# A change to a kernel

A Trainium2 kernel in raw Bass. Each change is traced through the code before it is run; then its result is given, and at the end why.

## The inputs

From the reference program:

~~~python
D_MODEL = 1024
BATCH = 1
SEQ = 512
DEPTH = 1
HGRN_KDIM = 128
HGRN_VDIM = 128
HGRN_HEADS = D_MODEL // HGRN_KDIM
HGRN_WIDTH = HGRN_HEADS * HGRN_KDIM
GLA_CHUNK = 64
SG_CHUNK = 128
SG_GROUP_CH = 128
SG_GROUPS = D_MODEL // SG_GROUP_CH
SG_WIDTH = SG_GROUPS * SG_GROUP_CH
IN_SPLITS = (HGRN_WIDTH, HGRN_WIDTH, HGRN_WIDTH, HGRN_WIDTH, HGRN_WIDTH,
             SG_WIDTH, SG_WIDTH, SG_WIDTH, D_MODEL, D_MODEL)
IN_WIDTH = 5 * HGRN_WIDTH + 3 * SG_WIDTH + 2 * D_MODEL
RMS_EPS = 1e-6
LN_EPS = 1e-5
LB_FLOOR = 1e-20
DEPTH_2 = 2
GRID_W = 64
CTX_LEN = 256
N_MIXERS = 2
BLK = 128
WINDOW = 128
ROPE_BASE = 10000.0
EPS = 1e-6
NEG_INF = -1e30
A_HEADS = 16
A_KV_HEADS = 4
A_GROUP = A_HEADS // A_KV_HEADS
A_HEAD_DIM = 64
A_WIDTH = A_HEADS * A_HEAD_DIM
A_KV_WIDTH = A_KV_HEADS * A_HEAD_DIM
A_IN = A_WIDTH + 2 * A_KV_WIDTH + A_WIDTH
B_HEADS = 16
B_NOPE = 64
B_ROPE = 32
B_V = 64
B_Q_RANK = 256
B_KV_RANK = 128
B_WIDTH = B_HEADS * B_V
_drawn_inputs = setup_inputs
def setup_inputs(seed=0):
    out = dict(first_inputs(seed))
    for name, value in second_inputs(seed + 1).items():
        if name != "x":
            out[name + "_2"] = value
    return out
def setup_inputs(seed=0):
    import zlib
    import numpy as np
    out = dict(_drawn_inputs(seed))
    spreads = {}
    factors = {'gnorm_w': 3.68,
     'ln_w': 5.623,
     'ln_b': 8.0,
     'b_s': 3.073,
     'norm_g_0_2': 8.0,
     'ada_b_0_2': 3.962,
     'a_sinks_0_2': 8.0,
     'norm_g_1_2': 8.0,
     'ada_b_1_2': 5.299,
     'b_q_norm_1_2': 8.0,
     'b_kv_norm_1_2': 8.0}
    for name, (base, spread) in spreads.items():
        noise = np.random.default_rng([zlib.crc32(name.encode()), seed]).standard_normal(out[name].shape)
        drawn = base * np.exp(spread * noise) if base else spread * noise
        out[name] = __import__('jax').numpy.asarray(drawn.astype(out[name].dtype))
    for name, factor in factors.items():
        out[name] = (out[name] * factor).astype(out[name].dtype)
    return out
~~~

## The kernel

This version passes the check below. Parts that the changes do not touch are left out, as marked.

~~~python
import concourse.bass as bass
from concourse import mybir
from contextlib import ExitStack
F32 = mybir.dt.float32
F32R = mybir.dt.float32r
U8 = mybir.dt.uint8
ACT = mybir.ActivationFunctionType
ALU = mybir.AluOpType
AX = mybir.AxisListType
P = 128
D = 1024
KT = D // P
S = 512
NT = S // P
C = 256
# ... lines 16 to 18 left out
STRIP = 256
# ... lines 20 to 39 left out
B_QK = B_NOPE + B_ROPE
ALL = C + S
NC = C // P
BLK = 128
NEG_INF = -1e30
EPS = 1e-6
class Phase:
    def __init__(self, before, iters, strips, counted=True):
        self.iters, self.strips = iters, strips
        self.split = [i for i, s in enumerate(strips) if s != "ada"]
        self.n0 = before.n0 + before.iters * len(before.strips) if before else 0
# ... lines 51 to 53 left out
        self.t0 = before.t0 + before.iters * before.per if before else 0
        assert len(strips) % 2 == 0 and len(self.split) % 2 == 0
        self.last = before.strips[-2:] if before else ()
    def n(self, it, s):
        return len(self.strips) * it + (self.n0 + s)
    def k(self, it, s):
        return len(self.split) * it + (self.k0 + sum(i < s for i in self.split))
# ... lines 61 to 74 left out
def block_kernel(nc, t):
    ctx = ExitStack()
    with ctx:
# ... lines 78 to 89 left out
        w_hi = at("w_hi", [P, 2, 2048], F32R, r_w)
        w_lo = at("w_lo", [P, 2, 2048], F32R, r_w + 16 * KB)
# ... lines 92 to 122 left out
        tmp = at("tmp", [P, 4, S], F32, r_tmp)
# ... lines 124 to 197 left out
        b_hi = at("b_hi", [P, KT, S], F32R, r_h)
        b_lo = at("b_lo", [P, KT, S], F32R, r_vs)
# ... lines 200 to 216 left out
        out_tok = at("out_tok", [P, NT, D], F32, r_yb)
        f_g = at("f_g", [P, KT, S], F32, r_s)
        f_sum = at("f_sum", [P, S], F32, r_tmp + 4 * KB)
        x_again = at("x_again", [P, NT, D], F32, r_s)
        x1T = xT
        ones = at("ones", [P, P], F32, region(512))
# ... lines 223 to 234 left out
        def cols(name):
            a, n = ROW[name]
            return vec[:, a:a + n]
# ... lines 238 to 241 left out
        f_inv = at("f_inv", [P, 3, NT], F32, r_lb + 320)
# ... lines 243 to 265 left out
        ps = ctx.enter_context(nc.psum_tensor("ps", [P, 8, S], F32))
# ... lines 267 to 270 left out
        s_lo = sem("s_lo")
        s_proj = sem("s_proj")
# ... lines 273 to 277 left out
        s_free = sem("s_free")
# ... lines 279 to 404 left out
        s_bol = sem("s_bol")
# ... lines 406 to 410 left out
        s_fg = sem("s_fg")
        s_fsq = sem("s_fsq")
        s_fsum = sem("s_fsum")
        s_fstat = sem("s_fstat")
        s_finv = sem("s_finv")
        s_froot = sem("s_froot")
        s_ft = sem("s_ft")
        s_fcp = sem("s_fcp")
        s_fe = [sem("s_fe0"), sem("s_fe1")]
        s_dve = sem("s_dve")
# ... lines 421 to 423 left out
        IN = {n: i * D for i, n in enumerate(
# ... lines 425 to 432 left out
        gates.n0, gates.a0 = heads.n(PAIRS, 0), N_HEAD
        merge = Phase(gates, KT // 2, MERGE_STRIPS)
        outs = Phase(merge, KT // 4, OUT_STRIPS)
        a_q = Phase(outs, 2, ("q", "q"))
        a_kv = Phase(a_q, 1, ("k", "v"))
        a_g = Phase(a_kv, 2, ("g", "g"))
        a_out = Phase(a_g, 2, ("o", "o"))
        b_in = Phase(a_out, 1, ("cq", "kv"))
        b_in.t0 += KT // 2
        b_g = Phase(b_in, 2, ("g", "g"))
        b_v = Phase(b_g, 1, ("v", "v"), counted=False)
# ... lines 444 to 449 stand in the diff
            return 16 * min(n + 1, N_FIRST) + max(0, min(n + 1, N_HEAD) - N_FIRST) + 16 * max(0, n + 1 - N_HEAD)
        def flat(x):
            return x[:, :, :].rearrange("p h s -> p (h s)")
        def quad_blocks(i):
            return list(range(NC)) + (list(range(max(i - 1, NC), min(i + 2, NC + NT))) if i >= NC else [])
        QUADS = [(g, i) for g in range(A_KV) for i in range(NC + NT)]
        BLOCKS = [[(g, b) for b in quad_blocks(i)] for g, i in QUADS]
        FIRST = [sum(len(b) for b in BLOCKS[:x]) for x in range(A_QUADS + 1)]
# ... lines 458 to 481 left out
        def k_of(a, slot, n=STRIP):
            return a[:, slot, 0:KT * n].rearrange("p (k n) -> p k n", k=KT)
# ... lines 484 to 489 left out
        def _(sp):
# ... lines 491 to 493 left out
            sp.dma_start(k_of(raw, 0), w_in[:, :, IN[HEAD_STRIPS[0]]:IN[HEAD_STRIPS[0]] + STRIP]).then_inc(s_raw[0], 32)
            for name in tuple(ROW)[5:]:
                sp.dma_start(vec_rows[ROW[name][0]:sum(ROW[name]), :], vector(name)).then_inc(s_const, 16)
            def load(ph, it, s, src):
                n = ph.n(it, s)
                if s >= 2 or ph.last or not (isinstance(it, int) and it == 0):
# ... lines 500 to 503 left out
                    else:
                        sp.wait_ge(s_lo, ph.k(it, s) - splits + 1)
# ... lines 506 to 509 left out
            def heads_it(it, s0=0):
                for s, kind in list(enumerate(HEAD_STRIPS))[s0:]:
                    if kind == "ada":
                        if it:
                            load(heads, it, s, [(k_of(raw, s % 2), ada_cols(heads.a(it, s)))])
                        continue
                    load(heads, it, s, [(k_of(raw, s % 2), w_in[:, :, it * STRIP + IN[kind]:(it + 1) * STRIP + IN[kind]])])
# ... lines 517 to 527 left out
            for it in range(gates.iters):
                for s in range(2):
                    g = 2 * it + s
                    load(gates, it, s, [(k_of(raw, s)[:, :, h * P:(h + 1) * P],
                                         w_in[:, :, IN[n] + g * P:IN[n] + (g + 1) * P]) for h, n in enumerate(("u", "gb"))])
            def merge_it(it):
                c = it * STRIP
                for s, kind in enumerate(MERGE_STRIPS):
# ... lines 536 to 540 left out
                    if (it, s) in MERGE_LOAD:
# ... lines 542 to 546 left out
                        sp.dma_start(k_of(ada_strip_w, n % 2), ada_cols(n)).then_inc(s_aw[n % 2], 16)
# ... lines 548 to 554 left out
            for it in range(outs.iters):
                for s in range(2):
                    load(outs, it, s, [(k_of(raw, s % 2), w_out[:, :, (2 * it + s) * STRIP:(2 * it + s + 1) * STRIP])])
                    if not (it or s):
                        sp.wait_ge(s_proj, merge.t(merge.iters - 1, MERGE_STRIPS.index("pa")) + 2)
# ... lines 560 to 573 left out
            sp.wait_ge(s_free, a_g.t0)
# ... lines 575 to 601 left out
            for m in range(B_HEADS // 2):
                if m >= 2:
                    sp.wait_ge(s_lo, b_up.k0 + m - 1)
# ... lines 605 to 608 left out
                for h, n0 in ((0, 0), (1, 2 * B_ROPE)):
                    sp.dma_start(dst[:, :, h, n0:n0 + B_NOPE], src[:, :, h, 0:B_NOPE]).then_inc(s_rup[m % 2], 16)
                    for r0 in (B_NOPE - n0, B_QK - n0):
                        sp.dma_start(dst[:, :, h, r0:r0 + B_ROPE], src[:, :, h, B_NOPE:B_QK]).then_inc(s_rup[m % 2], 16)
                if m == 1:
                    sp.wait_ge(s_lo, b_v.k(0, 0) + 1)
# ... lines 615 to 618 left out
            for n in range(NT):
                for h in range(2):
                    sp.wait_ge(s_fe[h], n + 1)
                    sp.dma_start(t["out"][0, n * P:(n + 1) * P, h * S:(h + 1) * S], out_tok[:, n, h * S:(h + 1) * S]).then_inc(s_out, 16)
            sp.wait_ge(s_out, 32 * NT)
        @block.scalar
        def _(act):
            def hi(ph, it, s, used=None, c=slice(0, 2 * D)):
                act.wait_ge(s_raw[s % 2], 16 * ph.n(it, s) + 32 - 16 * (s % 2))
                done = ph.t(it, s) - 2
                if used:
                    act.wait_ge(*used)
                elif not (isinstance(done, int) and done <= 0):
                    act.wait_ge(s_proj, done)
                nc.scalar.activation(w_hi[:, ph.w(s), c], raw[:, s % 2, c], ACT.Copy).then_inc(s_hi, 1)
            act.wait_ge(s_ones, 1)
            nc.scalar.activation(x0_st[:, 2, :], ones[:, 0:NT], ACT.Sqrt).then_inc(s_warm, 1)
# ... lines 636 to 639 left out
            def hi_half(n):
                c = slice(n * D, (n + 1) * D)
                nc.scalar.activation(w_hi[:, 0, c], raw[:, 0, c], ACT.Copy).then_inc((s_hi0, s_hi)[n], 1)
# ... lines 643 to 648 left out
            nc.scalar.activation(x0_st[:, 2, :], x0_st[:, 1, :], ACT.Sqrt).then_inc(s_rs, 1)
            act.wait_ge(s_rs, 1)
            for n in range(2, NT):
                nc.scalar.activation(x_tok[:, n, :], x_tok[:, n, :], ACT.Copy, scale=x0_st[:, 2, n:n + 1]).then_inc(s_xsa, 1)
# ... lines 653 to 656 left out
            for k in range(KT):
                act.wait_ge(s_xt, k + 1)
                nc.scalar.activation(h_hi[:, k, :], ps[:, k, :], ACT.Copy, scale=cols("norm_w")[:, k:k + 1]).then_inc(s_hh, 1)
            def set_up():
                act.wait_ge(s_wst, 1)
                nc.scalar.activation(wsT[:, :, :].rearrange("p g s -> p (g s)"), ps[:, 4:6, :].rearrange("p a s -> p (a s)"), ACT.Copy).then_inc(s_wst, 1)
# ... lines 663 to 665 left out
            def head_tiles(it, first):
                sig = 13 * it
                for s, kind in enumerate(HEAD_STRIPS):
# ... lines 669 to 675 left out
                    for j in range(2):
# ... lines 677 to 679 left out
                        if it == PAIRS - 1 and tt == 8:
                            act.wait_ge(s_ln, 3)
                            nc.scalar.activation(v_rstd[:, :], v_stat[:, :, 1], ACT.Sqrt).then_inc(s_ln, 1)
                        act.wait_ge(s_proj, heads.t(it, s) + j + 1)
# ... lines 684 to 686 left out
                        if kind == "v":
                            nc.scalar.activation(a, bank, ACT.Square).then_inc(s_sig, 1)
# ... lines 689 to 692 left out
                        elif kind in ("ff", "fb"):
                            nc.scalar.activation(a, bank, ACT.Sigmoid)
                            nc.scalar.activation(b, bank, ACT.Sigmoid, scale=-1.0).then_inc(s_sig, 1)
# ... lines 696 to 699 left out
                        if first and tt == 3:
                            act.wait_ge(s_wsum, 1)
                            nc.scalar.activation(ws_sum[:, :, :].rearrange("p g s -> p (g s)"), ps[:, 4:6, :].rearrange("p a s -> p (a s)"),
                                                 ACT.Copy).then_inc(s_wsum, 1)
# ... lines 704 to 717 left out
            def gla_act(g, tt):
                if tt == 0:
                    act.wait_ge(s_ks, g + 1)
                    act.wait_ge(s_y, g + 1)
                    nc.scalar.activation(kb[:, :, :], kb_new[:, :, :], ACT.Copy).then_inc(s_kcopy, 1)
# ... lines 723 to 726 left out
                    nc.scalar.activation(a_diag[:, :, :, :].rearrange("p h n s -> p (h n s)"),
                                         ps[:, 2:4, :].rearrange("p a s -> p (a s)"), ACT.Copy).then_inc(s_gcp_act, 1)
# ... lines 729 to 777 left out
            def merge_act(it):
                for s, kind in enumerate(MERGE_STRIPS):
# ... lines 780 to 792 left out
                    for j in range(2):
                        if kind in ("ma", "mb"):
                            act.wait_ge(s_proj, merge.t(it, s) + j + 1)
                            act.wait_ge(s_free, merge.t(it, s) + j - 1)
                            nc.scalar.activation(tmp[:, 2 * x + j, :], ps[:, j, :], ACT.Sigmoid).then_inc(s_sigm, 1)
            for it in range(0, merge.iters):
                merge_act(it)
            def merged_hi(*tiles):
                for k in tiles:
                    act.wait_ge(s_m, k // 2 + 1)
                    nc.scalar.activation(h_hi[:, k, :], merged[:, k, :], ACT.Copy).then_inc(s_mh, 1)
            act.wait_ge(s_proj, merge.t(merge.iters - 1, merge.split[1]) + 2)
# ... lines 805 to 808 left out
            for k in range(KT):
                act.wait_ge(s_xt, KT + k + 1)
                nc.scalar.activation(xT[:, k, :], ps[:, 2 + k % 4, :], ACT.Copy).then_inc(s_xe, 1)
# ... lines 812 to 815 left out
            for k in range(KT):
                act.wait_ge(s_ct, k + 1)
                nc.scalar.activation(xcT[:, k, :], ps[:, 6 + k % 2, 0:C], ACT.Copy).then_inc(s_ctx, 1)
            act.wait_ge(s_in2, 16)
            for n in range(NC):
                nc.scalar.activation(c_junk[:, :], c_tok[:, n, :], ACT.Square, accum_out=c_st[:, 0, n:n + 1]).then_inc(s_csq, 1)
# ... lines 822 to 824 left out
            def mod_hi(i, k, n, high, layer, o):
                shift = ada[:, 48 * layer + 2 * k + o:48 * layer + 2 * k + o + 1]
                src, scale = tmp[:, 2 + i % 2, 0:n], mods[:, o, k:k + 1]
# ... lines 828 to 832 left out
                nc.scalar.activation(high, src, ACT.Identity, scale=scale, bias=shift).then_inc(s_mhi, 1)
            def x_square(k):
                act.wait_ge(s_free, outs.t0 + k + 1)
                if k >= 3:
                    act.wait_ge(s_xsum, k - 1)
                nc.scalar.activation(tmp[:, k % 2, :] if k else x_sq1[:, :], x1T[:, k, :], ACT.Square).then_inc(s_xsq, 1)
# ... lines 839 to 844 left out
            nc.scalar.activation(c_st[:, 2, :], c_st[:, 1, :], ACT.Sqrt).then_inc(s_croot, 1)
# ... lines 846 to 858 left out
            nc.scalar.activation(x_st[:, 2, :, :], x_st[:, 1, :, :], ACT.Sqrt).then_inc(s_xroot, 1)
# ... lines 860 to 863 left out
            def gate_sig(ph, it, s, j, ctx_):
                act.wait_ge(s_proj, ph.t(it, s) + j + 1)
# ... lines 866 to 871 left out
            def a_stage(g, piece):
                if piece == 0:
                    if g >= 2:
                        act.wait_ge(s_asc, 4 * (NC + NT) * (g - 1))
                    nc.scalar.activation(kh_sk[g][:, :], k_all[:, g, :], ACT.Copy).then_inc(s_akh, 1)
                else:
# ... lines 878 to 880 left out
                    nc.scalar.activation(heads_of[r, :, half, :], q_all[r, 2 * g:2 * g + 2, :], ACT.Copy).then_inc(s_aqh, 1)
            seq = order([a_q, a_kv, a_g, a_out])
            for n, (ph, it, s) in enumerate(seq):
# ... lines 884 to 895 left out
                if ph is a_g:
                    for j in range(2):
                        gate_sig(ph, it, s, j, True)
                        if (it, s, j) == (1, 1, 0):
                            act.wait_ge(s_lo, a_out.k(0, 0) + 1)
# ... lines 901 to 908 left out
            def a_even(x, c):
# ... lines 910 to 912 left out
                nc.scalar.activation(turned_a(x, c)[:, :], ps[:, TURN_A[c % 3], :], ACT.Copy).then_inc(s_aph, 1)
            def a_split(g):
# ... lines 915 to 917 left out
                for k in (2 * g, 2 * g + 1):
                    nc.scalar.activation(a_hi(k), q_all[:, k, :], ACT.Copy).then_inc(s_agh, 1)
# ... lines 920 to 938 left out
            def e_square(k):
                act.wait_ge(s_free, a_out.t0 + k + 1)
# ... lines 941 to 946 left out
            def e_square_ctx(k):
                act.wait_ge(s_free, a_out.t0 + k + KT // 2 + 1)
                act.wait_ge(s_esum, k - 2 if k < 6 else k + 1)
                nc.scalar.activation(e_csq[:, k % 2, :], xcT[:, k, :], ACT.Square).then_inc(s_esq, 1)
# ... lines 951 to 960 left out
            nc.scalar.activation(e_st[:, 2, 0:NT], e_st[:, 1, 0:NT], ACT.Sqrt).then_inc(s_eroot, 1)
            hi(b_in, 0, 0)
            e_square_ctx(5)
            for n, k in enumerate(B_ORDER):
# ... lines 965 to 969 left out
                if n == 6:
                    act.wait_ge(s_proj, b_in.t0)
                if n == 7:
                    act.wait_ge(s_einv, 2)
                    nc.scalar.activation(e_st[:, 2, NT:NT + NC], e_st[:, 1, NT:NT + NC], ACT.Sqrt).then_inc(s_eroot, 1)
                mod_hi(2 * KT + n, k, S, h_hi[:, k, :], 1, 0)
            for j in range(2):
                act.wait_ge(s_free, b_in.t0 + j + 1)
                nc.scalar.activation(q_sq[:, j, :], cq[:, j, :], ACT.Square).then_inc(s_qsq, 1)
# ... lines 979 to 983 left out
            nc.scalar.activation(q_st[:, 2, :], q_st[:, 1, :], ACT.Sqrt).then_inc(s_qroot, 1)
            act.wait_ge(s_free, b_in.t0 + 3)
            nc.scalar.activation(kv_sq[:, :], ckv[:, :], ACT.Square).then_inc(s_kvsq, 1)
            for j in range(2):
                act.wait_ge(s_mt, 4 * KT + j + 1)
                nc.scalar.activation(cq_hi[:, j, :], ps[:, 6 + j, :], ACT.Copy).then_inc(s_mhi, 1)
            hi(b_g, 0, 1)
            act.wait_ge(s_kvinv, 1)
            nc.scalar.activation(kv_st[:, 2, :], kv_st[:, 1, :], ACT.Sqrt).then_inc(s_kvroot, 1)
            def up_hi(m):
# ... lines 994 to 997 left out
                nc.scalar.activation(w_hi[:, m % 2, c], raw[:, m % 2, c], ACT.Copy).then_inc(s_hi, 1)
            seq = order([b_g])
            for n, (ph, it, s) in enumerate(seq):
                if n + 1 == len(seq):
                    hi(b_v, 0, 0, None, slice(0, UP))
                elif n:
                    hi(*seq[n + 1])
# ... lines 1005 to 1008 left out
                if n == 0:
                    act.wait_ge(s_mt, 4 * KT + 3)
                    nc.scalar.activation(ckv_hi[:, :], ps[:, 6:8, :].rearrange("p a s -> p (a s)")[:, 0:ALL], ACT.Copy).then_inc(s_mhi, 1)
            def b_exp(x, u):
                act.wait_ge(s_bmax, 4 * x + u + 1)
                n = 4 * x + u
                nc.scalar.activation(prob_b[n % 8][:, :], prob_b[n % 8][:, :], ACT.Exp, bias=m_neg[:, n:n + 1], scale=-1.0,
                                     accum_out=p_sum[:, n:n + 1]).then_inc(s_bexp, 1)
            def b_copy(c):
# ... lines 1018 to 1021 left out
                nc.scalar.activation(turned_b(x, b)[:, :], ps[:, 4 + c % 2, :], ACT.Copy).then_inc(s_bcp, 1)
            def b_split(j):
# ... lines 1024 to 1026 left out
                nc.scalar.activation(b_hi[:, j, :], g_lat[:, j, :], ACT.Copy).then_inc(s_boh, 1)
            def b_high(m, part):
                if part < 2:
                    act.wait_ge(s_up, 4 * m + part + 1)
                    tk, n = (slice(0, C), C) if part else (slice(C, ALL), S)
                    for h in (2 * m, 2 * m + 1):
                        r = nope_rows(h)
                        last = nc.scalar.activation(k_bh[h % 4][r, tk], ps[r, up_bank(m, part), 0:n], ACT.Copy)
                    last.then_inc(s_kbh, 1)
                else:
                    h = 2 * m + part - 2
                    act.wait_ge(s_upe, 4 * m + part + 1 if m else 2 * part - 3)
                    nc.scalar.activation(q_bh[h % 4][:, :], raw_query(h)[:, :], ACT.Copy).then_inc(s_qbh, 1)
            def v_odd(nv):
                act.wait_ge(s_vp, nv + 1)
                nc.scalar.activation(vb[:, nv % B_KEYS, nv // B_KEYS * S:(nv // B_KEYS + 1) * S], ps[:, 2 + nv % 4, :],
                                     ACT.Copy).then_inc(s_vba, 1)
            hi(b_v, 0, 1, (s_proj, b_v.t0), slice(0, UP))
            v_odd(1)
            v_odd(3)
            act.wait_ge(s_free, b_v.t0 - 1)
            for h in range(2):
                nc.scalar.activation(k_bh[h][rope_rows(h), :], k_bh[2][slice(B_NOPE, P), :].bitcast(F32), ACT.Copy)
# ... lines 1050 to 1058 left out
            for x in range(B_QUADS + 1):
# ... lines 1060 to 1066 left out
                        b_high(x // 2 + 1, 2 * (x % 2) + (b > 0))
                if x < B_QUADS:
                    b_exp(x, 3)
                if x % 2 and x + 3 < B_QUADS:
                    up_hi((x + 3) // 2)
                if x % 2 and x >= 3:
                    b_split((x - 3) // 2)
                if x == B_QUADS - 2:
                    hi(b_out, 0, 0, (s_bsc, 4 * (B_QUADS - 2)))
# ... lines 1076 to 1099 stand in the diff
                pool.wait_ge(s_hi, (ph.k(it, s) if k is None else k) + 1)
                for a in range(c.start, c.stop, S):
                    p = slice(a, min(a + S, c.stop))
                    last = nc.gpsimd.tensor_tensor(w_lo[:, ph.w(s), p], raw[:, s % 2, p], w_hi[:, ph.w(s), p].bitcast(F32),
                                                   ALU.subtract)
                last.then_inc(s_lo, 1)
            nc.gpsimd.memset(cT[:, :], 0.0).then_inc(s_czero, 1)
            nc.gpsimd.memset(ones[:, :], 1.0).then_inc(s_ones, 1)
            for n in range(2):
                c = slice(n * D, (n + 1) * D)
                pool.wait_ge((s_hi0, s_hi)[n], 1)
                nc.gpsimd.tensor_tensor(w_lo[:, 0, c], raw[:, 0, c], w_hi[:, 0, c].bitcast(F32),
                                        ALU.subtract).then_inc((s_lo0, s_lo)[n], 1)
# ... lines 1113 to 1119 left out
            def split_y(g):
                pool.wait_ge(s_ybh, g + 1)
                nc.gpsimd.tensor_tensor(yb_lo[:, g, :], tmp[:, 3, :], yb_hi[:, g, :].bitcast(F32), ALU.subtract).then_inc(s_ybl, 1)
# ... lines 1123 to 1134 left out
            for it in range(0, merge.iters):
                for x, s in enumerate(merge.split[1:]):
# ... lines 1137 to 1222 left out
            def b_split(j):
                pool.wait_ge(s_boh, j + 1)
                nc.gpsimd.tensor_tensor(b_lo[:, j, :], g_lat[:, j, :], b_hi[:, j, :].bitcast(F32), ALU.subtract).then_inc(s_bol, 1)
# ... lines 1226 to 1250 left out
        def _(dve):
            v = nc.vector
            chain = {"n": 0}
            def link(ins):
                chain["n"] = chain["n"] + 1
                ins.then_inc(s_dve, 1)
                dve.wait_ge(s_dve, chain["n"])
# ... lines 1258 to 1260 left out
            v.reciprocal(x0_st[:, 1, :], x0_st[:, 1, :]).then_inc(s_ms, 1)
# ... lines 1262 to 1326 left out
            def gla_norm(g):
# ... lines 1328 to 1330 left out
                v.reciprocal(g_ms[:, 1, :], g_ms[:, 0, :]).then_inc(s_gms, 1)
            def gla_out(g):
                dve.wait_ge(s_gla, 13 * g + 13)
                gate = y_a[:, bass.ds(2 * g, 2), :]
                v.scalar_tensor_tensor(kb[:, :, :], ps[:, 4:6, :], cols("gnorm_w"), gate, ALU.mult, ALU.mult).then_inc(s_gcp_dve, 1)
# ... lines 1336 to 1338 left out
            def norm_v():
# ... lines 1340 to 1345 left out
                v.reciprocal(v_stat[:, :, 1], v_rstd[:, :]).then_inc(s_ln, 1)
# ... lines 1347 to 1625 left out
            st = ps[:, 2, 4 * NT:6 * NT].rearrange("p (n a) -> p n a", a=2)
# ... lines 1627 to 1646 left out
            for it in range(a_q.iters):
                for s in range(2):
                    for j in range(2):
                        m = 4 * it + 2 * s + j
                        dve.wait_ge(s_proj, a_q.t(it, s) + j + 1)
# ... lines 1652 to 1656 left out
            for j in range(2):
                dve.wait_ge(s_proj, a_kv.t(0, 0) + j + 1)
# ... lines 1659 to 1661 left out
                v.tensor_copy(tmp[:, 2 * j, 0:C], ps[:, 2 * j + 1, 0:C]).then_inc(s_kk, 1)
                dve.wait_ge(s_kk, j + 1)
                dve.sem_inc(s_free, 1)
            for j in range(2):
                dve.wait_ge(s_proj, a_kv.t(0, 1) + j + 1)
# ... lines 1667 to 1710 left out
            def a_inverse(x):
                u = 4 * x
                dve.wait_ge(s_asums, x + 1)
                v.reciprocal(r_inv[:, u:u + 4], r_inv[:, u:u + 4]).then_inc(s_ainv, 1)
# ... lines 1715 to 1724 left out
            dve.wait_ge(s_free, a_out.t0)
# ... lines 1726 to 1757 left out
            def add_lat(k):
                dve.wait_ge(s_proj, a_out.t0 + k + 1)
                return v.scalar_tensor_tensor(x1T[:, k, :], ps[:, 2 * (k % 2), :], ada_a[:, 2, k, 0:1], x1T[:, k, :], ALU.mult, ALU.add)
            def add_ctx(k):
                dve.wait_ge(s_proj, a_out.t0 + k + 1 + (KT // 2 if k >= KT // 2 else 0))
                return v.scalar_tensor_tensor(xcT[:, k, :], ps[:, 2 * (k % 2) + 1, 0:C], ada_a[:, 2, k, 1:2], xcT[:, k, :],
                                              ALU.mult, ALU.add)
            def e_inverse(c, n0, n):
                st = ps[:, 5, c + 2 * n:c + 3 * n]
                link(v.tensor_reduce(st, ps[:, 5, c:c + 2 * n].rearrange("p (a c) -> p c a", a=2), AX.X, ALU.add))
                link(v.tensor_scalar(st, st, 1.0 / D, EPS, ALU.mult, ALU.add))
                v.reciprocal(e_st[:, 1, n0:n0 + n], st).then_inc(s_einv, 1)
            for k in range(KT):
# ... lines 1771 to 1776 left out
                if k == 3:
                    ada_b = modulation(1, "norm_g_1_2")
# ... lines 1779 to 1801 left out
            for j in range(2):
                dve.wait_ge(s_proj, b_in.t0 + j + 1)
# ... lines 1804 to 1806 left out
            st = ps[:, 4, 2 * NT:3 * NT]
            link(v.tensor_reduce(st, ps[:, 4, 0:2 * NT].rearrange("p (a c) -> p c a", a=2), AX.X, ALU.add))
            link(v.tensor_scalar(st, st, 1.0 / B_QR, EPS, ALU.mult, ALU.add))
            v.reciprocal(q_st[:, 1, :], st).then_inc(s_qinv, 1)
            dve.wait_ge(s_proj, b_in.t0 + 3)
            v.tensor_copy(ckv[:, C:ALL], ps[:, 2, :])
            v.tensor_copy(ckv[:, 0:C], ps[:, 0, 0:C]).then_inc(s_free, 1)
            dve.wait_ge(s_proj, b_in.t0 + 4)
# ... lines 1815 to 1823 left out
            st = ps[:, 5, NT + NC:2 * (NT + NC)]
            link(v.tensor_scalar(st, ps[:, 5, 0:NT + NC], 1.0 / B_KVR, EPS, ALU.mult, ALU.add))
            v.reciprocal(kv_st[:, 1, :], st).then_inc(s_kvinv, 1)
# ... lines 1827 to 1894 left out
            def b_max(x, u):
# ... lines 1896 to 1900 left out
                v.tensor_tensor_reduce(out=prob_b[n % 8][:, :], in0=src, in1=no_mask[:, 0:1].to_broadcast([P, ALL]),
                                       scale=-float(B_QK) ** -0.5, scalar=-NEG_INF, op0=ALU.add, op1=ALU.min,
                                       accum_out=m_neg[:, n:n + 1]).then_inc(s_bmax, 1)
            def b_inverse(x):
                dve.wait_ge(s_bexp, 4 * x + 4)
                v.reciprocal(r_inv[:, 4 * x:4 * x + 4], p_sum[:, 4 * x:4 * x + 4]).then_inc(s_binv, 1)
# ... lines 1907 to 1914 left out
            for x in range(B_QUADS + 2):
                for u in range(4):
                    if x < B_QUADS:
                        b_max(x, u)
                    if x == 0 and u < 3:
                        key_rope((3, 2, 3)[u], u > 0)
                    if u == 1 and x >= 2:
                        b_done(x - 2)
                    if u == 1 and 1 <= x <= B_QUADS:
# ... lines 1924 to 1949 stand in the diff
            pe.wait_ge(s_ones, 1)
            pe.wait_ge(s_sq, 1)
            for n in range(20):
                mm(ps[:, 6, 0:P], ones[:, :], ones[:, :], start=True, stop=True)
            pe.wait_ge(s_const, N_CONST)
            nc.tensor.transpose(ps[:, 7, P:P + 2 * GCH], ln_rows[0:2 * GCH, :], ident[0:2 * GCH, 0:2 * GCH])
            nc.tensor.transpose(ps[:, 7, 0:VROWS], vec_rows[0:VROWS, :], ident[0:VROWS, 0:VROWS]).then_inc(s_vt, 1)
            for a in range(2):
                pe.wait_ge(s_xsd, a + 1)
# ... lines 1959 to 1971 left out
            def first_tile():
                pe.wait_ge(s_ones, 1)
                pe.wait_ge(s_lo0, 1)
                wh, wl = k_of(w_hi, 0), k_of(w_lo, 0)
                for k in range(KT):
                    if k == KT // 2:
                        pe.wait_ge(s_lo, 1)
                    pe.wait_ge(s_hl, k + 1)
                    mm(ps[:, 0, :], wh[:, k, 0:P], h_hi[:, k, :], start=(k == 0), stop=False)
                    mm(ps[:, 0, :], wh[:, k, 0:P], h_lo[:, k, :], start=False, stop=False)
                    last = mm(ps[:, 0, :], wl[:, k, 0:P], h_hi[:, k, :], start=False, stop=(k == KT - 1))
                last.then_inc(s_proj, 1)
            def weight_sums():
                pe.wait_ge(s_wst, 2)
                for a in range(2):
                    last = mm(ps[:, 4 + a, :], ones[:, :], wsT[:, 4 * a:4 * a + 4, :].rearrange("p g s -> p (g s)"), start=True, stop=True)
                last.then_inc(s_wsum, 1)
            def project(ph, it, s, j, tok, xh=h_hi, xl=h_lo, ready=None):
                pe.wait_ge(s_lo, ph.k(it, s) + 1)
                t0 = ph.t(it, s) + j
                if not (isinstance(t0, int) and t0 < 2):
                    pe.wait_ge(s_free, t0 - 1)
                wh, wl = k_of(w_hi, ph.w(s)), k_of(w_lo, ph.w(s))
                if tok:
                    for n in range(2):
                        tk = slice((2 * j + n) * P, (2 * j + n + 1) * P)
                        out = ps[:, j, n * STRIP:(n + 1) * STRIP]
                        for k in range(KT):
                            mm(out, h_hi[:, k, tk], wh[:, k, :], start=(k == 0), stop=False)
                            mm(out, h_hi[:, k, tk], wl[:, k, :], start=False, stop=False)
                            last = mm(out, h_lo[:, k, tk], wh[:, k, :], start=False, stop=(k == KT - 1))
                else:
                    c = slice(j * P, (j + 1) * P)
                    for k in range(KT):
                        if ready:
                            pe.wait_ge(ready[0], ready[1] + k + 1)
                        mm(ps[:, j, :], wh[:, k, c], xh[:, k, :], start=(k == 0), stop=False)
                        mm(ps[:, j, :], wh[:, k, c], xl[:, k, :], start=False, stop=False)
                        last = mm(ps[:, j, :], wl[:, k, c], xh[:, k, :], start=False, stop=(k == KT - 1))
                last.then_inc(s_proj, 1)
            def ada_strip(ph, it, s, bank):
# ... lines 2013 to 2015 left out
                w = k_of(raw, s % 2)
# ... lines 2017 to 2192 left out
            def project2(ph, it, s, j, lat, ctx_, c, kt=KT, k_n=STRIP, ready=None):
                pe.wait_ge(s_lo, ph.k(it, s) + 1)
                pe.wait_ge(s_free, ph.t(it, s) + j - 1)
                wh, wl = k_of(w_hi, s % 2, k_n), k_of(w_lo, s % 2, k_n)
# ... lines 2197 to 2203 left out
                last.then_inc(s_proj, 1)
# ... lines 2205 to 2210 left out
            def weigh3(out, ph, s, c, x, k, kt=KT, k_n=STRIP):
                wh, wl = k_of(w_hi, s % 2, k_n), k_of(w_lo, s % 2, k_n)
# ... lines 2213 to 2218 left out
            pe.wait_ge(s_lo, a_q.k(0, 0) + 1)
            pe.wait_ge(s_mlo, KT)
            pe.wait_ge(s_free, outs.t0 + KT)
# ... lines 2222 to 2238 left out
            for j in range(2):
# ... lines 2240 to 2242 left out
                last.then_inc(s_proj, 1)
# ... lines 2244 to 2248 left out
            for j in range(2):
                pe.wait_ge(s_lo, a_kv.k(0, 1) + 1)
                pe.wait_ge(s_free, a_kv.t(0, 1) + j - 1)
                wh, wl = k_of(w_hi, 1), k_of(w_lo, 1)
# ... lines 2253 to 2260 left out
                last.then_inc(s_proj, 1)
            both(a_g)
            def a_scores(x, h):
# ... lines 2264 to 2270 left out
                else:
                    pe.wait_ge(s_free, a_out.t0 - 1 + u)
# ... lines 2273 to 2323 left out
            for it in range(2):
                for s in range(2):
                    for j in range(2):
                        pe.wait_ge(s_lo, a_out.k(it, s) + 1)
                        pe.wait_ge(s_free, a_out.t(it, s) + j - 1)
                        wh, wl, c = k_of(w_hi, s), k_of(w_lo, s), slice(j * P, (j + 1) * P)
# ... lines 2330 to 2338 left out
                        last.then_inc(s_proj, 1)
            def out_ctx(m):
                s, j = m // 2 % 2, m % 2
                if m >= 6:
                    pe.wait_ge(s_free, a_out.t0 + m + KT // 2 - 1)
                wh, wl, c = k_of(w_hi, s), k_of(w_lo, s), slice(j * P, (j + 1) * P)
# ... lines 2345 to 2350 left out
                last.then_inc(s_proj, 1)
# ... lines 2352 to 2359 left out
            e_stat(NT, tmp[:, (KT - 1) % 2, :], NT).then_inc(s_estat, 1)
# ... lines 2361 to 2365 left out
            pe.wait_ge(s_lo, b_in.k(0, 0) + 1)
            pe.wait_ge(s_free, b_in.t0 - 1)
            for n, k in enumerate(B_ORDER):
                pe.wait_ge(s_mlo, 2 * KT + n + 1)
                for j in range(2):
                    o, wh, wl, c = ps[:, j, :], k_of(w_hi, 0), k_of(w_lo, 0), half(j)
# ... lines 2372 to 2374 left out
                    if n == KT - 1:
                        last.then_inc(s_proj, 1)
# ... lines 2377 to 2384 left out
            pe.wait_ge(s_free, b_in.t0)
            pe.wait_ge(s_lo, b_in.k(0, 1) + 1)
# ... lines 2387 to 2395 left out
            for j in range(2):
                pe.wait_ge(s_free, b_in.t0 + j + 1)
                for k in range(KT):
                    last = weigh3(ps[:, j, 0:C], b_in, 1, half(j, B_ROPE), HC, k, k_n=B_KVR + B_ROPE)
                last.then_inc(s_proj, 1)
# ... lines 2401 to 2419 left out
            def up(m, part):
                s, j = m % 2, part % 2
                bank = ps[:, up_bank(m, part), :]
                if part == 0:
                    pe.wait_ge(s_lo, (b_up.k0 + m if m else b_v.k(0, 1)) + 1)
                if m:
                    pe.wait_ge(s_upe, 4 * m + part)
                elif part == 2:
                    pe.wait_ge(s_free, b_v.t0)
                if part >= 2:
                    for k in range(2):
# ... lines 2431 to 2433 left out
                        last = mm(bank, w_lo[:, s, c], cq_hi[:, k, :], start=False, stop=(k == 1))
                else:
# ... lines 2436 to 2438 left out
                    mm(o, w_hi[:, s, c], ckv_hi[:, tk], start=True, stop=False)
                    mm(o, w_hi[:, s, c], ckv_lo[:, tk], start=False, stop=False)
                    last = mm(o, w_lo[:, s, c], ckv_hi[:, tk], start=False, stop=True)
                last.then_inc(s_up, 1)
            for nv in range(2 * B_KEYS):
# ... lines 2444 to 2447 left out
                if i == 0:
                    pe.wait_ge(s_lo, (b_up.k0 if s else b_v.k(0, 0)) + 1)
# ... lines 2450 to 2453 left out
                mm(out, ckv_hi[:, tk], v_cols(w_hi, s), start=True, stop=False)
                mm(out, ckv_hi[:, tk], v_cols(w_lo, s), start=False, stop=False)
                mm(out, ckv_lo[:, tk], v_cols(w_hi, s), start=False, stop=True).then_inc(s_vp, 1)
# ... lines 2457 to 2505 left out
            for x in range(B_QUADS + 1):
# ... lines 2507 to 2511 left out
                        up(x // 2 + 1, 2 * (x % 2) + (b > 0))
                    if b < 4 and x < B_QUADS:
                        b_scores(x, 2 + b // 2)
                if x < B_QUADS - 1:
                    b_scores(x + 1, 0)
                    b_scores(x + 1, 1)
                if x:
                    for b in range(B_KEYS):
# ... lines 2520 to 2548 stand in the diff
    i = np.arange(P)
    masks = np.zeros((7, P, P), np.float32)
    for l in range(7):
        b = 2 ** l
        masks[l] = (i[:, None] // (2 * b) == i[None, :] // (2 * b)) & (i[:, None] // b != i[None, :] // b)
    row, col = np.arange(S) // 64, np.arange(S) % 64
    def rotary(dim, heads, ahead=0):
        nf = dim // 4
# ... lines 2557 to 2560 left out
        cos = np.concatenate([np.ones((ahead, S), np.float32), np.cos(ang).T])
# ... lines 2562 to 2572 left out
OUT_SHAPE = (1, S, D)
# ... lines 2574 to 2588 left out
~~~

## The check

Each version is built for the chip and then run in the instruction-level simulator with its race detector on. The run must end, and the outputs must be finite and agree with the reference within bounds. A version can fail by a data race, a semaphore race, a deadlock, NaN or inf, wrong values, a read of memory that it has not written, or a refusal by the build. The simulator fills memory that was never written with NaN and refuses most reads of bytes that still belong to an earlier tile. The race detector takes semaphore waits and drains, with what follows from them, as order. Queue order serves between TensorE's matmuls and transposes, except in the row-tile case below; on another engine it does not order a compute instruction's write after an earlier compute instruction's read, whatever the distance. It also counts as data races, when nothing orders them, two engines on one PSUM bank and 32-partition quadrant, reads included; two matmuls from different row tiles of one tiling mode into one bank and quadrant; and two Pool instructions in which different Q7 cores both read or both write the same 16 partitions, the cores being counted from each operand's start partition. A wait on an engine's compute instruction covers its earlier compute instructions. Most reads of SBUF or PSUM bytes last written under another tensor's name are refused, padding included.

## Change 1, to the kernel above

~~~diff
--- before.py
+++ after.py
@@ -444,6 +444,8 @@
         b_up = Phase(b_v, B_HEADS // 4, ("up", "up"), counted=False)
         b_out = Phase(b_up, 2, ("o", "o"))
         b_out.n0 -= B_HEADS // 2
+        LAST = [(k, slice(0, S)) for k in range(KT - 2)]
+        LAST += [(k, slice(h * C, (h + 1) * C)) for h in range(2) for k in (KT - 2, KT - 1)]
         def evacuated(n):
             return n + 2 * (n >= N_HEAD)
         def ada_count(n):
@@ -1076,24 +1078,29 @@
             hi(b_out, 0, 1, (s_bsc, 4 * B_QUADS))
             b_split(KT - 1)
             nc.scalar.activation(f_inv[:, 0, :], ones[:, 0:NT], ACT.Sqrt)
-            for k in range(KT):
-                if k in (2, 4):
-                    hi(b_out, 1, k // 2 - 1)
-                if k == NT + 1:
+            def f_scale(h):
+                n0, n1 = 2 * h, 2 * h + 2
+                act.wait_ge(s_finv, h + 1)
+                nc.scalar.activation(f_inv[:, 2, n0:n1], f_inv[:, 1, n0:n1], ACT.Sqrt).then_inc(s_froot, 1)
+                act.wait_ge(s_froot, h + 1)
+                act.wait_ge(s_fcp, NT)
+                for n in range(n0, n1):
+                    half = out_tok[:, n, 0:S]
+                    nc.scalar.activation(half, half, ACT.Copy, scale=f_inv[:, 2, n:n + 1]).then_inc(s_fe[0], 1)
+            for i, (k, c) in enumerate(LAST):
+                if i in (2, 4):
+                    hi(b_out, 1, i // 2 - 1)
+                if i == NT + 1:
                     act.wait_ge(s_ft, 1)
                     for n in range(NT):
                         nc.scalar.activation(out_tok[:, n, 0:S], ps[:, 2 + n, :], ACT.Copy).then_inc(s_fcp, 1)
-                act.wait_ge(s_free, b_out.t0 + k + 1)
+                act.wait_ge(s_free, b_out.t0 + i + 1)
                 if k >= 3:
                     act.wait_ge(s_fsum, k - 2)
-                nc.scalar.activation(tmp[:, k % 2, :] if k else f_sum[:, :], x1T[:, k, :], ACT.Square).then_inc(s_fsq, 1)
-            act.wait_ge(s_finv, 1)
-            nc.scalar.activation(f_inv[:, 2, :], f_inv[:, 1, :], ACT.Sqrt).then_inc(s_froot, 1)
-            act.wait_ge(s_froot, 1)
-            act.wait_ge(s_fcp, NT)
-            for n in range(NT):
-                half = out_tok[:, n, 0:S]
-                nc.scalar.activation(half, half, ACT.Copy, scale=f_inv[:, 2, n:n + 1]).then_inc(s_fe[0], 1)
+                nc.scalar.activation(tmp[:, k % 2, c] if k else f_sum[:, :], x1T[:, k, c], ACT.Square).then_inc(s_fsq, 1)
+                if i == len(LAST) - 2:
+                    f_scale(0)
+            f_scale(1)
         @block.gpsimd
         def _(pool):
             def lo(ph, it, s, c=slice(0, 2 * D), k=None):
@@ -1924,26 +1931,30 @@
                         b_inverse(x - 1)
                     if x < B_QUADS - 2 and (x % 2, u) in UP_AT:
                         up(x // 2 + 1, UP_AT[x % 2, u])
-            for k in range(KT):
-                dve.wait_ge(s_proj, b_out.t0 + k + 1)
-                v.scalar_tensor_tensor(x1T[:, k, :], ps[:, k % 2, :], ada_b[:, 2, k, 0:1], x1T[:, k, :],
+            def f_scale(h):
+                dve.wait_ge(s_fstat, h + 1)
+                st = ps[:, 4, 16 * h + 4:16 * h + 6]
+                link(v.tensor_reduce(st, ps[:, 4, 16 * h:16 * h + 4].rearrange("p (a n) -> p n a", a=2), AX.X, ALU.add))
+                link(v.tensor_scalar(st, st, 1.0 / D, EPS, ALU.mult, ALU.add))
+                v.reciprocal(f_inv[:, 1, 2 * h:2 * h + 2], st).then_inc(s_finv, 1)
+                dve.wait_ge(s_froot, h + 1)
+                dve.wait_ge(s_ft, h + 2)
+                for n in range(2 * h, 2 * h + 2):
+                    v.tensor_scalar(out_tok[:, n, S:2 * S], ps[:, (6, 7, 2, 3)[n], :], f_inv[:, 2, n:n + 1], None, ALU.mult).then_inc(s_fe[1], 1)
+            for i, (k, c) in enumerate(LAST):
+                dve.wait_ge(s_proj, b_out.t0 + i + 1)
+                v.scalar_tensor_tensor(x1T[:, k, c], ps[:, k % 2, c], ada_b[:, 2, k, 0:1], x1T[:, k, c],
                                        ALU.mult, ALU.add).then_inc(s_free, 1)
-                dve.wait_ge(s_free, b_out.t0 + k + 1)
-                v.tensor_scalar(f_g[:, k, :], x1T[:, k, :], cols("final_g_2")[:, k:k + 1], None, ALU.mult).then_inc(s_fg, 1)
+                dve.wait_ge(s_free, b_out.t0 + i + 1)
+                v.tensor_scalar(f_g[:, k, c], x1T[:, k, c], cols("final_g_2")[:, k:k + 1], None, ALU.mult).then_inc(s_fg, 1)
                 if 1 <= k < KT - 1:
-                    dve.wait_ge(s_fsq, k + 1)
+                    dve.wait_ge(s_fsq, i + 1)
                     if k >= 2:
                         dve.wait_ge(s_fsum, k - 1)
-                    v.tensor_tensor(f_sum[:, :], f_sum[:, :], tmp[:, k % 2, :], ALU.add).then_inc(s_fsum, 1)
-            dve.wait_ge(s_fstat, 1)
-            st = ps[:, 4, 2 * NT:3 * NT]
-            link(v.tensor_reduce(st, ps[:, 4, 0:2 * NT].rearrange("p (a n) -> p n a", a=2), AX.X, ALU.add))
-            link(v.tensor_scalar(st, st, 1.0 / D, EPS, ALU.mult, ALU.add))
-            v.reciprocal(f_inv[:, 1, :], st).then_inc(s_finv, 1)
-            dve.wait_ge(s_froot, 1)
-            dve.wait_ge(s_ft, 2)
-            for n in range(NT):
-                v.tensor_scalar(out_tok[:, n, S:2 * S], ps[:, (6, 7, 2, 3)[n], :], f_inv[:, 2, n:n + 1], None, ALU.mult).then_inc(s_fe[1], 1)
+                    v.tensor_tensor(f_sum[:, c], f_sum[:, c], tmp[:, k % 2, c], ALU.add).then_inc(s_fsum, 1)
+                if i == len(LAST) - 2:
+                    f_scale(0)
+            f_scale(1)
         @block.tensor
         def _(pe):
             mm = nc.tensor.matmul
@@ -2520,29 +2531,48 @@
                         b_weigh(x - 1, b)
                     b_spread(x - 1)
             pe.wait_ge(s_bmax, 4 * B_QUADS)
-            def f_turn(k):
-                pe.wait_ge(s_fg, k + 1)
+            def f_turn(i):
+                k, c = LAST[i]
+                pe.wait_ge(s_fg, i + 1)
                 if k == NT:
                     pe.wait_ge(s_fcp, 2)
-                for n in range(NT):
+                for n in range(c.start // P, c.stop // P):
                     bank = 2 + n if k < NT else (6, 7, 2, 3)[n]
                     last = nc.tensor.transpose(ps[:, bank, k % NT * P:(k % NT + 1) * P], f_g[:, k, n * P:(n + 1) * P], ident[:, :])
                 if k % NT == NT - 1:
                     last.then_inc(s_ft, 1)
-            for k in range(KT):
-                it, s, j = k // 4, k // 2 % 2, k % 2
-                project(b_out, it, s, j, False, b_hi, b_lo, (s_bol, 0) if k == 0 else None)
-                if k:
-                    f_turn(k - 1)
-            pe.wait_ge(s_fsum, KT - 2)
-            pe.wait_ge(s_fcp, NT)
-            for n in range(NT):
-                mm(ps[:, 4, n:n + 1], f_sum[:, n * P:(n + 1) * P], ones[:, 0:1], start=True, stop=True)
-            pe.wait_ge(s_fsq, KT)
-            for n in range(NT):
-                last = mm(ps[:, 4, NT + n:NT + n + 1], tmp[:, (KT - 1) % 2, n * P:(n + 1) * P], ones[:, 0:1], start=True, stop=True)
-            last.then_inc(s_fstat, 1)
-            f_turn(KT - 1)
+            def f_stats(h):
+                pe.wait_ge(s_fsum, KT - 2 + h)
+                pe.wait_ge(s_fcp, NT)
+                for n in range(2):
+                    mm(ps[:, 4, 16 * h + n:16 * h + n + 1], f_sum[:, (2 * h + n) * P:(2 * h + n + 1) * P], ones[:, 0:1], start=True, stop=True)
+                pe.wait_ge(s_fsq, KT + 2 * h)
+                for n in range(2):
+                    last = mm(ps[:, 4, 16 * h + 2 + n:16 * h + 3 + n], tmp[:, 1, (2 * h + n) * P:(2 * h + n + 1) * P], ones[:, 0:1],
+                              start=True, stop=True)
+                last.then_inc(s_fstat, 1)
+            def half_tile(i):
+                k, c = LAST[i]
+                s, j = k // 2 % 2, k % 2
+                pe.wait_ge(s_lo, b_out.k(1, s) + 1)
+                pe.wait_ge(s_free, b_out.t0 + i - 1)
+                wh, wl, o = k_of(w_hi, s), k_of(w_lo, s), slice(j * P, (j + 1) * P)
+                for x in range(KT):
+                    mm(ps[:, j, c], wh[:, x, o], b_hi[:, x, c], start=(x == 0), stop=False)
+                    mm(ps[:, j, c], wh[:, x, o], b_lo[:, x, c], start=False, stop=False)
+                    last = mm(ps[:, j, c], wl[:, x, o], b_hi[:, x, c], start=False, stop=(x == KT - 1))
+                last.then_inc(s_proj, 1)
+            for i, (k, c) in enumerate(LAST):
+                if k < KT - 2:
+                    project(b_out, k // 4, k // 2 % 2, k % 2, False, b_hi, b_lo, (s_bol, 0) if k == 0 else None)
+                else:
+                    half_tile(i)
+                if i == len(LAST) - 2:
+                    f_stats(0)
+                if i:
+                    f_turn(i - 1)
+            f_stats(1)
+            f_turn(len(LAST) - 1)
 NSPLIT_H = sum(s != "ada" for s in HEAD_STRIPS)
 def tables():
     import numpy as np
~~~

### Trace

1. Hunks in order.
- Hunk 1 adds `LAST`: i=0..5 are (k=i, 0:512), then i=6 (6, 0:256), i=7 (7, 0:256), i=8 (6, 256:512), i=9 (7, 256:512).
- Hunk 2 (ScalarE): the loop runs over `LAST`, and `f_scale(h)` scales two token tiles. It touches `f_inv`, `out_tok`, `tmp`, s_finv, s_froot, s_fe[0], s_fsq, s_fcp.
- Hunk 3 (VectorE): the same loop with `f_scale(h)`. It touches bank 4 columns 16h..16h+5, banks 6, 7, 2, 3, `x1T`, `f_g`, `f_sum`, and s_free, s_fg, s_fsum, s_finv, s_fe[1].
- Hunk 4 (TensorE): `f_turn(i)` by halves, `f_stats(h)` in bank 4, `half_tile(i)` in banks 0 and 1, and s_ft, s_fstat, s_proj.

2. Banks 0 and 1. `half_tile(i)` waits `s_free >= b_out.t0 + i - 1`, so entry i-2 has been evacuated. Entry 6 (bank 0) follows entry 4, entry 7 (bank 1) follows 5, entry 8 (bank 0) follows 6, and entry 9 (bank 1) follows 7. Can VectorE read one of these banks while TensorE writes it? It reads bank k%2 only after `s_proj >= b_out.t0 + i + 1`, and the next writer of that bank waits for its s_free. Entries alternate parity throughout, so this closes.

3. Weights. `hi(b_out, 1, 0)` at i=2 and `hi(b_out, 1, 1)` at i=4 have the same indices as before. Entries 6..9 have s=1 (k//2%2 = 3%2) and wait `b_out.k(1, 1) + 1` on s_lo. No later load replaces slot 1 in the printed lines. The operands `wh[:, x, o]` (128 columns) and `b_hi[:, x, c]` (256 columns) give an output of 256 fp32, within one bank. Bits cleared by the start flag of entry 8 in bank 0 touch no open group, because entry 6 has ended. Its data in columns 0:256 was already consumed.

4. Squares and sums. s_fsq rises once per entry to 10. s_fsum rises at i=1..5 (1..5), at i=6 (6) and at i=8 (7). ScalarE waits `s_fsum >= k - 2`. Entry 6 overwrites slot 0 after sum k=4 (count 4), and entry 7 overwrites slot 1 after sum k=5 (count 5). Entries 8 and 9 write the upper halves, last read by those same two sums. VectorE at i=8 waits s_fsq >= 9 and s_fsum >= 5. The upper half of `f_sum` was last written by sum 5, and sum 6 touched only 0:256. All values fit.

5. Transposes. s_ft becomes 1 at entry 3, 2 at entry 7 and 3 at entry 9. Entry 7 covers n=0,1 in banks 6 and 7, and entry 9 covers n=2,3 in banks 2 and 3. `dve.wait_ge(s_ft, h + 2)` asks for 2 and then 3. When VectorE reads banks 6 and 7 in `f_scale(0)`, the remaining TensorE transposes are entries 8 and 9, in banks 2 and 3. `if k == NT: pe.wait_ge(s_fcp, 2)` still fires once, at entry 4, before banks 2 and 3 are rewritten. This closes.

6. Is there a deadlock around i=8? TensorE runs `half_tile(8)`, then `f_stats(0)` with s_fsum >= 6 (sum i=6), s_fcp >= 4 and s_fsq >= 8 (square i=7). None of these needs either engine's `f_scale(0)`. VectorE at i=8 gets s_proj, ScalarE squares entry 8, and both enter `f_scale(0)`. s_fstat=1 gives s_finv=1, then s_froot=1. TensorE goes on to `f_turn(7)`, which raises s_ft to 2. There is no cycle. At the end, `f_stats(1)` needs s_fsq >= 10, from ScalarE after its `f_scale(0)`, which depends only on the above. There is no cycle there either.

7. Output stores. s_fe[0] and s_fe[1] each rise four times in n order, as the store loop expects. `f_inv[:, 2, n0:n1]` is read by VectorE after s_froot >= h+1 and by ScalarE after its own wait. Halves of `f_inv` are disjoint between h=0 and h=1.

8. Bank 4, first half. `f_stats(0)` writes columns 0..3 after s_fcp >= 4, so ScalarE's copy out of bank 4 is finished. VectorE waits s_fstat >= 1 before the reduce. This is ordered.

9. Bank 4, second half. Is VectorE's work in `f_scale(0)` over before `f_stats(1)` writes the same bank? VectorE there does a `tensor_reduce` that reads columns 0:4 and writes 4:6 of bank 4, a `tensor_scalar` in place, and a `reciprocal` reading 4:6 that increments s_finv. TensorE's waits after `f_stats(0)` are:
- `f_turn(7)`: s_fg >= 8.
- `half_tile(9)`: s_lo, and s_free >= b_out.t0 + 8, which VectorE raised at i=7.
- `f_turn(8)`: s_fg >= 9, raised at i=8 before `f_scale(0)`.
- `f_stats(1)`: `s_fsum >= KT - 2 + 1` = 7, raised by the sum of i=8, again before `f_scale(0)`, and s_fcp >= 4, which is old.

The next instructions are the two matmuls into `ps[:, 4, 16:17]` and `ps[:, 4, 17:18]`. No wait ahead of them follows the reduce, the scalar op or the reciprocal. In the other direction, VectorE waited only for s_fstat >= 1, from `f_stats(0)`, so its accesses are not ordered after these matmuls.

10. Does the later `pe.wait_ge(s_fsq, KT + 2 * h)` = 10 help? Square 9 comes after ScalarE's wait on s_finv >= 1, so it covers VectorE's bank 4 accesses. It stands after the first pair of matmuls, though, so it protects only columns 18 and 19. The first pair stays unordered.

11. Do the disjoint columns (16, 17 against 0..5) excuse it? The Trainium skill's PSUM page says that a TensorE write and a VectorE access to one bank and quadrant collide even at different addresses, and that software must guard by bank and quadrant. Both sides cover all 128 partitions, so all four quadrants are shared. The 24 matmuls of `half_tile(9)` may put time between the two in practice, but duration is not a semaphore order.

12. `f_scale(1)` on VectorE follows s_fstat >= 2 and TensorE writes bank 4 no more, so that end is clean. Its reads of banks 2 and 3 follow s_ft >= 3.

13. Weighing. The counts, slots, transposes and progress all hold, and the values would be right if nothing collided. The one fault is the first pair of matmuls of `f_stats(1)` against VectorE's bank 4 work in `f_scale(0)`, with no semaphore path either way. The forecast is a data race in the form of a PSUM bank conflict. The small remaining chance of passing rests on the detector not pairing accesses separated in time.

Verdict before the run: it fails with a data race (chance of passing: 8 in 100).

### Result

The version failed with a data race.

~~~text
PsumBankConflict: PSUM bank conflict (core 0): PE WRITE(ps) and the earlier DVE WRITE(ps) both use PSUM bank 4, partitions 0-31, and nothing orders them: the earlier instruction is DVE instruction #1537 and engine PE is only synchronized with DVE instructions through #1535.
Prior Instruction I-6305 : DVE TensorScalarPtr wait:S[s_dve]>=164 out=[dt.float32@ps_set+2052:[[4096, 128], [1, 2]]] in=[dt.float32@ps_set+2052:[[4096, 128], [1, 2]], 0.0009765625, 0.000001] op0=AluOpType.mult reverse0=False op1=AluOpType.add reverse1=False apply_transpose=False is_tensor_scalar_addr=False is_scalar_tensor_tensor=False is_tensor_tensor_scan=False negate_second_output=False  update:S[s_dve]++1
Current Instruction I-15352 :  PE Matmult wait:S[s_fcp]>=4 out=[dt.float32@ps_set+2064:[[4096, 128], [1, 1]]] in=[dt.float32@ones_207_set:[[128, 128], [1, 1]], dt.float32@f_sum_205_set+256:[[512, 128], [1, 128]]] start_tensor_calc=True stop_tensor_calc=True tile_size=(128, 128) tile_position=(0, 0) 
~~~

## Trying a fix

Step 9 found it. PE's output at 2064 is bank 4 column 16, first matmul of `f_stats(1)`; DVE's at 2052 is column 4, the `tensor_scalar` in `f_scale(0)`, instruction #1537. PE is synchronized only through #1535. A wait for the `reciprocal`'s `s_finv` increment must precede that matmul.

~~~diff
--- before.py
+++ after.py
@@ -2543,4 +2543,6 @@
                     last.then_inc(s_ft, 1)
             def f_stats(h):
+                if h:
+                    pe.wait_ge(s_finv, h)
                 pe.wait_ge(s_fsum, KT - 2 + h)
                 pe.wait_ge(s_fcp, NT)
~~~

The `reciprocal` is VectorE's last bank 4 access in `f_scale(0)`, so `s_finv >= 1` orders all of them before both pairs in `f_stats(1)`. It needs only `s_fstat >= 1`, already raised by `f_stats(0)`, so no cycle forms. The second `s_finv` increment follows the first on VectorE. Banks 2, 3, 6 and 7 and the square and sum counts also hold; a fault hidden behind the first remains the main risk. Chance of passing: 92 in 100.

The patched version passed the check.

The pass confirms that the missing order was the only fault the check found; the patched version was not run on a chip. The wait cures it without surplus order, and gives up only overlap of the first pair in `f_stats(1)` with VectorE's bank 4 work. "must precede that matmul" is too strict about the semaphore waited on: moving `pe.wait_ge(s_fsq, KT + 2 * h)` above that pair would order it too, through ScalarE's wait on `s_finv`.

## Why change 1 failed

The deciding rule is the check's and the Trainium skill's PSUM page's: two engines on one bank and quadrant need order, even at different columns. The kernel before the change issued all statistics matmuls before its single `s_fstat` increment, and TensorE wrote bank 4 no more.

A simultaneous access would raise an error on a chip; 24 matmuls of `half_tile(9)` lie between, so an actual overlap is unsettled.

The trace in hindsight. Steps 9 and 10 decided it and hold: one lists each wait between `f_stats(0)` and the first matmul of `f_stats(1)`, the other limits the `s_fsq >= 10` wait to columns 18 and 19. The message settles step 13's doubt for this pair: it names VectorE's write as the earlier one and reports the pair because nothing orders the two. The patched version keeps the schedule, weights, transposes and stores of steps 2 to 7, so the check accepted them. Step 3's statement about weight slot 1 covered printed lines only.

To carry over. When a statistics step that used one PSUM bank once is split into two passes, check that the second pass's first matmul into that bank is ordered, directly or through another engine, after the other engine's last access of the first pass, or that it goes to another bank; disjoint columns in the same bank and quadrant do not replace that order.
